# A change to a kernel

A Trainium2 kernel in Tile. Each change is traced through the code before it is run; then its result is given, and at the end why.

## The reference

~~~python
import math
import jax, jax.numpy as jnp
from jax import lax
import numpy as np
D_MODEL = 2048
BATCH = 1
SEQ = 512
DEPTH = 1
D_MIX = D_MODEL
D_A = D_MIX // 2
D_B = D_MIX - D_A
N_HEADS_A = 8
HD_A = D_A // N_HEADS_A
N_GROUPS_B = 8
CHUNK = 128
CONV_W = 3
EMB_DIM = 33
N_BANDS = (EMB_DIM - 1) // 2
FILTER_ORDER = 64
DECAY_TARGET = 1e-2
FAST_DECAY_PCT = 0.3
SLOW_DECAY_PCT = 1.5
D_FF = 5504
D_IN = 2 * D_A + 3 * D_B
EPS = 1e-6
kernel_name = "hybrid_sgu_hyena_convglu_encoder"
def rms_norm(x, g):
    xf = x.astype(jnp.float32)
    y = xf * lax.rsqrt(jnp.mean(xf * xf, axis=-1, keepdims=True) + EPS)
    return (y * g.astype(jnp.float32)).astype(x.dtype)
def dwconv3(x, w, b):
    xp = jnp.pad(x, ((0, 0), (1, 1), (0, 0)))
    return xp[:, :-2] * w[0] + xp[:, 1:-1] * w[1] + xp[:, 2:] * w[2] + b
def positional_features(L):
    t = jnp.linspace(0.0, 1.0, L, dtype=jnp.float32)[:, None]
    w = (2.0 * math.pi / L) * jnp.arange(L, dtype=jnp.float32)[:, None]
    f = jnp.linspace(1e-4, N_BANDS - 1, N_BANDS, dtype=jnp.float32)[None]
    z = jnp.concatenate([t, jnp.cos(f * w), -jnp.sin(f * w)], axis=-1)
    return z, t
def hyena_filter(L, w1, b1, w2, b2, w3, b3, freq, wout):
    f32 = jnp.float32
    z, t = positional_features(L)
    fr = freq.astype(f32)
    h = jnp.sin(fr * (z @ w1.astype(f32) + b1.astype(f32)))
    h = jnp.sin(fr * (h @ w2.astype(f32) + b2.astype(f32)))
    h = jnp.sin(fr * (h @ w3.astype(f32) + b3.astype(f32)))
    h = h @ wout.astype(f32)
    max_decay = math.log(DECAY_TARGET) / FAST_DECAY_PCT
    min_decay = math.log(DECAY_TARGET) / SLOW_DECAY_PCT
    deltas = jnp.abs(jnp.linspace(min_decay, max_decay, D_B, dtype=f32))
    window = jnp.exp(-t * jnp.concatenate([deltas, deltas])[None])
    h = h * window
    h_fwd, h_bwd = h[:, :D_B], h[:, D_B:]
    k = jnp.concatenate([h_fwd, jnp.zeros((1, D_B), f32), h_bwd[:0:-1]], axis=0)
    l1 = jnp.sum(jnp.abs(k), axis=0, keepdims=True)
    return k / (l1 + EPS)
def bidir_long_conv(v, k):
    L = v.shape[1]
    V = jnp.fft.rfft(v.astype(jnp.float32), n=2 * L, axis=1)
    K = jnp.fft.rfft(k, n=2 * L, axis=0)
    return jnp.fft.irfft(V * K[None], n=2 * L, axis=1)[:, :L]
def setup_inputs(seed: int = 0) -> dict:
    key = jax.random.key(seed)
    ks = jax.random.split(key, 32)
    def nrm(k, shape, scale):
        return jax.random.normal(k, shape, jnp.float32) * scale
    def gain(k, shape):
        return 1.0 + 0.02 * jax.random.normal(k, shape, jnp.float32)
    Dp = DEPTH
    return {
        "x": nrm(ks[0], (BATCH, SEQ, D_MODEL), 1.0),
        "norm1_g": gain(ks[1], (Dp, D_MODEL)),
        "w_in": nrm(ks[2], (Dp, D_MODEL, D_IN), D_MODEL ** -0.5),
        "sgu_norm_g": gain(ks[3], (Dp, D_A)),
        "sgu_w": nrm(ks[4], (Dp, N_HEADS_A, CHUNK, CHUNK), CHUNK ** -0.5),
        "sgu_b": gain(ks[5], (Dp, N_HEADS_A, CHUNK)),
        "hy_conv_w": nrm(ks[6], (Dp, CONV_W, 3 * D_B), CONV_W ** -0.5),
        "hy_conv_b": nrm(ks[7], (Dp, 3 * D_B), 0.02),
        "hy_f_w1": nrm(ks[8], (Dp, EMB_DIM, FILTER_ORDER), EMB_DIM ** -0.5),
        "hy_f_b1": nrm(ks[9], (Dp, FILTER_ORDER), 0.1),
        "hy_f_w2": nrm(ks[10], (Dp, FILTER_ORDER, FILTER_ORDER), FILTER_ORDER ** -0.5),
        "hy_f_b2": nrm(ks[11], (Dp, FILTER_ORDER), 0.1),
        "hy_f_w3": nrm(ks[12], (Dp, FILTER_ORDER, FILTER_ORDER), FILTER_ORDER ** -0.5),
        "hy_f_b3": nrm(ks[13], (Dp, FILTER_ORDER), 0.1),
        "hy_f_freq": gain(ks[14], (Dp, FILTER_ORDER)),
        "hy_f_wout": nrm(ks[15], (Dp, FILTER_ORDER, 2 * D_B), FILTER_ORDER ** -0.5),
        "hy_d_skip": nrm(ks[16], (Dp, D_B), 1.0),
        "outnorm_a_g": gain(ks[17], (Dp, D_A)),
        "outnorm_b_g": gain(ks[18], (Dp, D_B)),
        "w_out": nrm(ks[19], (Dp, D_MIX, D_MODEL), D_MIX ** -0.5),
        "norm2_g": gain(ks[20], (Dp, D_MODEL)),
        "ffn_w_up": nrm(ks[21], (Dp, D_MODEL, 2 * D_FF), D_MODEL ** -0.5),
        "ffn_dw_w": nrm(ks[22], (Dp, CONV_W, D_FF), CONV_W ** -0.5),
        "ffn_dw_b": nrm(ks[23], (Dp, D_FF), 0.02),
        "ffn_w_down": nrm(ks[24], (Dp, D_FF, D_MODEL), D_FF ** -0.5),
        "final_g": gain(ks[25], (D_MODEL,)),
    }
def reference(x, norm1_g, w_in, sgu_norm_g, sgu_w, sgu_b, hy_conv_w, hy_conv_b,
              hy_f_w1, hy_f_b1, hy_f_w2, hy_f_b2, hy_f_w3, hy_f_b3, hy_f_freq,
              hy_f_wout, hy_d_skip, outnorm_a_g, outnorm_b_g, w_out, norm2_g,
              ffn_w_up, ffn_dw_w, ffn_dw_b, ffn_w_down, final_g):
    B, L, _ = x.shape
    n_chunks = L // CHUNK
    for l in range(DEPTH):
        h = rms_norm(x, norm1_g[l])
        p = h @ w_in[l]
        a_u = p[..., :D_A]
        a_v = p[..., D_A:2 * D_A]
        b_in = p[..., 2 * D_A:]
        zu = jax.nn.gelu(a_u, approximate=False)
        zv = rms_norm(jax.nn.gelu(a_v, approximate=False), sgu_norm_g[l])
        zv = zv.reshape(B, n_chunks, CHUNK, N_HEADS_A, HD_A)
        s = jnp.einsum('hij,bcjhd->bcihd', sgu_w[l], zv)
        s = s + sgu_b[l].T[None, None, :, :, None]
        y_a = zu * s.reshape(B, L, D_A)
        b_c = dwconv3(b_in, hy_conv_w[l], hy_conv_b[l])
        bx0 = b_c[..., :D_B]
        bx1 = b_c[..., D_B:2 * D_B]
        bv = b_c[..., 2 * D_B:]
        k = hyena_filter(L, hy_f_w1[l], hy_f_b1[l], hy_f_w2[l], hy_f_b2[l],
                         hy_f_w3[l], hy_f_b3[l], hy_f_freq[l], hy_f_wout[l])
        u = bv * bx1
        yc = bidir_long_conv(u, k).astype(x.dtype) + u * hy_d_skip[l]
        y_b = bx0 * yc
        merged = jnp.concatenate([rms_norm(y_a, outnorm_a_g[l]),
                                  rms_norm(y_b, outnorm_b_g[l])], axis=-1)
        x = x + merged @ w_out[l]
        h = rms_norm(x, norm2_g[l])
        gv = h @ ffn_w_up[l]
        g = dwconv3(gv[..., :D_FF], ffn_dw_w[l], ffn_dw_b[l])
        val = gv[..., D_FF:]
        x = x + (jax.nn.gelu(g, approximate=False) * val) @ ffn_w_down[l]
    return rms_norm(x, final_g)
_first_inputs = setup_inputs
def setup_inputs(seed=0):
    import zlib
    import numpy as np
    out = dict(_first_inputs(seed))
    spreads = {}
    factors = {'sgu_norm_g': 7.714,
     'sgu_b': 7.231,
     'hy_conv_b': 2.989,
     'hy_f_b1': 7.845,
     'hy_f_b2': 7.543,
     'hy_f_b3': 5.288,
     'hy_f_freq': 8.0,
     'outnorm_a_g': 5.229,
     'outnorm_b_g': 5.114,
     'norm2_g': 4.725,
     'ffn_dw_b': 6.721,
     'final_g': 2.728}
    for name, (base, spread) in spreads.items():
        noise = np.random.default_rng([zlib.crc32(name.encode()), seed]).standard_normal(out[name].shape)
        drawn = base * np.exp(spread * noise) if base else spread * noise
        out[name] = __import__('jax').numpy.asarray(drawn.astype(out[name].dtype))
    for name, factor in factors.items():
        out[name] = (out[name] * factor).astype(out[name].dtype)
    return out
_narrow_inputs = setup_inputs
def setup_inputs(seed=0):
    out = dict(_narrow_inputs(seed))
    wider = {'sgu_norm_g': 4.72, 'sgu_b': 4.7, 'outnorm_a_g': 3.3, 'outnorm_b_g': 3.33, 'final_g': 3.07}
    for name, times in wider.items():
        mean = out[name].mean()
        out[name] = (mean + times * (out[name] - mean)).astype(out[name].dtype)
    return out
_drawn_inputs = setup_inputs
def setup_inputs(seed=0):
    import zlib
    import numpy as np
    out = dict(_drawn_inputs(seed))
    spreads = {}
    factors = {}
    for name, (base, spread) in spreads.items():
        noise = np.random.default_rng([zlib.crc32(name.encode()), seed]).standard_normal(out[name].shape)
        drawn = base * np.exp(spread * noise) if base else spread * noise
        out[name] = __import__('jax').numpy.asarray(drawn.astype(out[name].dtype))
    for name, factor in factors.items():
        out[name] = (out[name] * factor).astype(out[name].dtype)
    return out
~~~

## The kernel

This version passes the check below. Parts that the changes do not touch are left out, as marked.

~~~python
import math
from contextlib import ExitStack
from itertools import chain
import numpy as np
import concourse.bass as bass
import concourse.tile as tile
from concourse import mybir
from concourse.masks import make_identity
from concourse._compat import with_exitstack
F32 = mybir.dt.float32
F32R = mybir.dt.float32r
AF = mybir.ActivationFunctionType
ALU = mybir.AluOpType
P = 128
D = 2048
L = 512
NT = L // P
KD = D // P
DA = 1024
CB = 1024
DFF = 5504
# ... lines 22 to 26 left out
CC = 256
NCC = CB // CC
QUARTER = {0: ("11", 0, 0), 1: ("12", 0, 1), 2: ("22", 1, 1), 4: ("21", 1, 0)}
# ... lines 30 to 33 left out
KS = 8
# ... lines 35 to 41 left out
def encoder_kernel(ctx: ExitStack, tc: tile.TileContext, a: dict, out: bass.AP):
    nc = tc.nc
    ACT, DVE, POOL, PE, SP = nc.scalar, nc.vector, nc.gpsimd, nc.tensor, nc.sync
    def f32(ap):
        return ap.bitcast(F32)
    def pool(name, side=None, space=None, stack=None):
        kw = dict(name=name, bufs=1, reuse_waits="tile")
        if side:
            kw["side"] = side
        if space:
            kw["space"] = space
        return (stack or ctx).enter_context(tc.tile_pool(**kw))
    psum = pool("psum", space=bass.MemoryType.PSUM)
    def bank(name):
        return psum.tile([P, 512], F32, tag="mm", name=name, bufs=4)
    def sbank(name):
        return psum.tile([P, 512], F32, tag="sd", name=name, bufs=4)
    const = pool("const")
    wp = pool("wp")
    dram = pool("dram", space=bass.MemoryType.DRAM)
    w_in, w_out = a["w_in"][0], a["w_out"][0]
    w_up, w_dn = a["ffn_w_up"][0], a["ffn_w_down"][0]
    groups = [(j, min(4, NFF - j)) for j in range(0, NFF, 4)]
    last = len(groups) - 1
    plan = []
    def plan_proj(src, c0, nf):
        plan.extend((src, k0, 2, c0, nf * P) for k0 in range(0, KD, 2))
    ffn_order = []
    for gi in range(len(groups)):
# ... lines 71 to 77 stand in the diff
            ffn_order += U
            for n, r in zip(((0, 2, 3, 2), (2, 2, 1, 2), (1, 2, 1, 3))[2 if half and gi == last else half], R):
                ffn_order += [r] + S[:n]
                S = S[n:]
    ffn_order += [("L", k0, q) for q in range(4) for k0 in range(0, groups[last][1], 2)]
    for c0 in (0, 512, DA, DA + 512):
        plan_proj(w_in, c0, 4)
    for g in range(2):
        plan_proj(w_in, 3 * CB + g * 512, 4)
        plan_proj(w_in, 4 * CB + g * 512, 4)
    for g in range(2):
        plan_proj(w_in, 2 * CB + g * 512, 4)
    for half in range(2):
        for q in range(4):
            plan.extend((w_out, half * 8 + k0, 2, q * 512, 512) for k0 in range(0, 8, 2))
    for e in ffn_order:
        if e[0] == "R":
            _, kind, gi, k0 = e
            j0, nf = groups[gi]
            plan.append((w_up, k0, 2, (0 if kind == "gate" else DFF) + j0 * P, nf * P))
        else:
            plan.append(e)
    raws, split_units = {}, {}
    st_ = {"dma": 0, "pre": 0, "split": 0, "use": 0}
    def load_raw(key):
        src, k0, nk, c0, n = key
        raw = wp.tile([P, 2, 512], F32, tag="raw", name="raw", bufs=3)
        rows = src[k0 * P : (k0 + nk) * P, c0 : c0 + n].rearrange("(k p) c -> p k c", p=P)
        if st_["dma"] == 0:
            for k in range(nk):
                SP.dma_start(raw[:, k : k + 1, :n], rows[:, k : k + 1, :])
        else:
            SP.dma_start(raw[:, :nk, :n], rows)
        return raw
    def exact_pair(hi, lo, src, eng=DVE):
        ACT.copy(hi, src)
        eng.tensor_tensor(lo, src, f32(hi), ALU.subtract)
# ... lines 115 to 117 left out
    def load(i):
        e = plan[i]
        if e[0] in ("S", "U"):
            key, u = e[:3], e[3]
            if u in QUARTER:
                name, ks, dh = QUARTER[u]
                raw = special["raw"]()
                if e[0] == "S":
                    j0, q = groups[e[1]][0], e[2] + 2 * dh
                    rows = w_dn[j0 * P : (j0 + 4) * P, q * 512 : (q + 1) * 512]
                    SP.dma_start(raw, rows.rearrange("(k s p) c -> p s k c", s=2, p=P)[:, ks])
                else:
                    j0, nf = groups[e[2]]
                    c0 = (0 if e[1] == "gate" else DFF) + (j0 + 2 * dh) * P
                    n = min(2, nf - 2 * dh) * P
                    rows = w_up[: KS * P, c0 : c0 + n].rearrange("(j s p) c -> p s j c", s=2, p=P)[:, ks]
                    r4 = by_four(raw)
                    if n < 256:
                        POOL.memset(r4[:, :, n:], 0.0)
                    SP.dma_start(r4[:, :, :n], rows)
                sraws[key, name] = raw
        elif e[0] == "L":
            _, k0, q = e
            raws[i] = load_raw((w_dn, groups[last][0] + k0, min(2, groups[last][1] - k0), q * 512, 512))
# ... lines 142 to 147 left out
    def prepare_to(n):
        while st_["pre"] < min(n, len(plan)):
            i = st_["pre"]
            dma_to(i + 1)
            if plan[i][0] in ("S", "U"):
# ... lines 153 to 158 left out
    def split_to(n):
        while st_["split"] < min(n, len(plan)):
            i = st_["split"]
            prepare_to(i + 1)
            raw = raws.pop(i)
            if plan[i][0] == "L":
                hi, lo, nk = special["last"](*plan[i][1:])
                exact_pair(hi, lo, raw[:, :nk, :])
            else:
                nk, n_ = (2, 512) if plan[i][0] in ("S", "U") else (plan[i][2], plan[i][4])
                hi = wp.tile([P, 2, 512], F32R, tag="hi", name="hi", bufs=3)
                lo = wp.tile([P, 2, 512], F32R, tag="lo", name="lo", bufs=3)
                if i == 0:
                    for k in range(nk):
                        exact_pair(hi[:, k, :n_], lo[:, k, :n_], raw[:, k, :n_])
                else:
                    exact_pair(hi[:, :nk, :n_], lo[:, :nk, :n_], raw[:, :nk, :n_])
            split_units[i] = (hi, lo)
            st_["split"] += 1
    def next_unit(key, between=None):
        i = st_["use"]
        if isinstance(key[0], str):
            assert plan[i] == key, (i, key, plan[i])
        else:
            assert plan[i][1:] == key[1:] and plan[i][0] is key[0], (i, key)
        prepare_to(i + 3)
        if between:
            between()
        split_to(i + 3)
        dma_to(i + 4)
        st_["use"] += 1
        return split_units.pop(i)
    def drain(gen):
        for _ in gen:
# ... lines 193 to 202 left out
    hH = Apool.tile([P, KD, L], F32R, name="hH")
    hL = Apool.tile([P, KD, L], F32R, name="hL")
# ... lines 205 to 207 left out
    cols1 = const.tile([P, KD + 4], F32, name="cols1")
    ACT.dma_start(cols1, a["cols"][:, : KD + 4])
    fcol = cols1[:, KD:]
# ... lines 211 to 216 left out
    xq = [xpool.tile([P, 4, L], F32, tag="xq", name="xq", bufs=4) for _ in range(4)]
    def load_x(k, n):
        SP.dma_start(xq[k // 4][:, k % 4 : k % 4 + n, :], a["xT"][:, k : k + n, :])
# ... lines 220 to 242 left out
    def rsqrt(r, ss, n):
        DVE.tensor_scalar(r, ss, 1.0 / n, EPS, ALU.mult, ALU.add)
        POOL.tensor_tensor(r, r, nhalf.broadcast_to(list(r.shape)), ALU.pow)
    def rms_col(acc, n, name):
        nt = acc.shape[-1] // P
        o = sbank("mc")
# ... lines 249 to 253 left out
    def row_of(r, name, nt=NT):
        o = sbank("mr")
# ... lines 256 to 258 left out
        ACT.copy(row[:, : nt * P], o[:, : nt * P])
        return row
    def square_into(acc, src, tmp, first, eng=None):
        if first:
            ACT.activation(acc, src, AF.Square)
        else:
            ACT.activation(tmp, src, AF.Square)
            (eng or POOL).tensor_tensor(acc, acc, tmp, ALU.add)
    def split_scaled(h, l, src, g):
        ACT.activation(h, src, AF.Copy, scale=g)
        DVE.scalar_tensor_tensor(l, src, g, f32(h), ALU.mult, ALU.subtract)
# ... lines 270 to 274 left out
    def load_xn(n):
        for i in range(len(xn), n):
            xn.append(xpool.tile([P, D // 2], F32, tag="xn", name="xn", bufs=2))
# ... lines 278 to 283 left out
    khat_d = dram.tile([NCC, P, 4 * 2 * CC], F32, name="khat_d")
# ... lines 285 to 293 left out
    def mlp_mm(i):
        hp = sbank("hp")
# ... lines 296 to 299 left out
    def mlp_sin(hp, i):
        n_ = hp.shape[0]
        s = fm.tile([P, L], F32, tag="s", name="s", bufs=1)[:n_, :]
        DVE.tensor_scalar(s, hp, fcol[:n_, i : i + 1], fcol[:n_, 3:4], ALU.add, ALU.mult)
        n = fm.tile([P, L], F32, tag="n", name="n", bufs=1)[:n_, :]
        DVE.tensor_scalar(n, s, 1.0 / TWO_PI, MAGIC, ALU.mult, ALU.add)
        DVE.tensor_scalar(n, n, MAGIC, None, ALU.subtract)
        for c in (C1, C2, C3):
            DVE.scalar_tensor_tensor(s, n, -c, s, ALU.mult, ALU.add)
# ... lines 309 to 311 left out
        hcur.append(h)
    h3 = fm.tile([P, L], F32R, name="h3")
    h0 = fm.tile([P, P], F32R, name="h0")
    def mlp_out():
        h = hcur[-1]
        t = fm.tile([P, L], F32R, name="h3t")
        ACT.copy(t, h)
        ACT.copy(h3[:FO, :], h[:FO, :])
        DVE.tensor_tensor(h3[FO:, :], h[FO:, :], f32(t[FO:, :]), ALU.subtract)
        DVE.tensor_copy(h0, f32(h3[:, :P]))
        DVE.tensor_scalar(h0[:, 0:1], f32(h0[:, 0:1]), 0.0, None, ALU.mult)
    def load_pair(H, Lo, raw, src, eng=ACT):
        eng.dma_start(raw, src)
        return lambda: exact_pair(H, Lo, raw)
    def forward_mm(cs, tab, rH, rL):
        Hs, Ls = tab
        res = []
        for half in range(2):
            o = sbank("fw")
            ov = o.rearrange("p (m c) -> p m c", m=2)
            for m in range(2):
                r = 2 * half + m
                mm3(ov[:, m, :], Hs[:, r, cs, :], Ls[:, r, cs, :], rH[:, r, :], rL[:, r, :], True, True)
            res.append(o)
        return res
    def butterfly(G, U, T):
        DVE.tensor_tensor(G[:, 0, :, 0, :], U[:, :, 0, :], U[:, :, 1, :], ALU.add)
        DVE.tensor_tensor(G[:, 1, :, 0, :], U[:, :, 0, :], U[:, :, 1, :], ALU.subtract)
        DVE.tensor_tensor(G[:, 0, 0, 1, :], T[:, 0, 0, :], T[:, 1, 1, :], ALU.subtract)
        DVE.tensor_tensor(G[:, 0, 1, 1, :], T[:, 1, 0, :], T[:, 0, 1, :], ALU.add)
        DVE.tensor_tensor(G[:, 1, 0, 1, :], T[:, 0, 0, :], T[:, 1, 1, :], ALU.add)
# ... lines 343 to 345 left out
    tab_pair = load_pair(tabH, tabL, fm.tile([P, 4, 2, P], F32, name="traw"), a["fwd"], SP)
    SP.dma_start(cols, a["cols"])
    def filter_pieces(tab):
# ... lines 349 to 360 left out
        def norm(c, ab):
            lp = sbank("lp")
# ... lines 363 to 365 left out
            DVE.tensor_scalar(rr, lp[:, 0:2], EPS, None, ALU.add)
            DVE.reciprocal(rr, rr)
            DVE.tensor_scalar(rr, rr, 1.0 / 512.0, None, ALU.mult)
# ... lines 369 to 374 left out
        for c in range(NCC):
            hh = []
            for d in range(2):
                h = fp.tile([P, NT, CC], F32, tag=f"h{d}", name=f"h{d}", bufs=1)
                for half in range(2):
                    o = sbank("fh")
                    ov = o.rearrange("p (m c) -> p m c", m=2)
                    for m in range(2):
                        tt = half * 2 + m
# ... lines 384 to 386 left out
                    hs = slice(half * 2, half * 2 + 2)
                    DVE.tensor_tensor(h[:, hs, :], ov, win[:, hs, :], ALU.mult)
                hh.append(h)
# ... lines 390 to 394 left out
            U = fp.tile([P, 2, 2, CC], F32, tag="U", name="U", bufs=1)
            T = fp.tile([P, 2, 2, CC], F32, tag="T", name="T", bufs=1)
# ... lines 397 to 453 left out
    def projA(src, c0, nf, done, rhs=None):
        ps = four("pa", nf) if rhs else [bank("pa") for _ in range(nf)]
        for k0 in range(0, KD, 2):
            hi, lo = next_unit((src, k0, 2, c0, nf * P))
            for kk in range(2):
                k = k0 + kk
                bh, bl = rhs(k) if rhs else (hH[:, k, :], hL[:, k, :])
                for f in range(nf):
                    fs_ = slice(f * P, (f + 1) * P)
# ... lines 463 to 483 left out
    def projB(g):
        ps = [bank("pv") for _ in range(NT)]
        for k0 in range(0, KD, 2):
            hi, lo = next_unit((w_in, k0, 2, DA + g * 512, 512))
# ... lines 488 to 622 left out
    def sgu_pieces():
        rv = const.tile([P, NT], F32, name="rv")
        DVE.tensor_tensor(rv, ssv[:, :, 0], ssv[:, :, 1], ALU.add)
        rsqrt(rv, rv, DA)
        acc_a = const.tile([P, L], F32, tag="acc", name="acc_a", bufs=1)
        def zsplit(h):
# ... lines 629 to 633 left out
            for t in range(NT):
                DVE.scalar_tensor_tensor(
                    zL[:, t, :], zs[t], rv[:, t : t + 1], f32(zH[:, t, :]), ALU.mult, ALU.subtract
# ... lines 637 to 642 left out
        for h in range(NH):
            if h + 1 < NH:
                z.append(zsplit(h + 1))
            zH, zL = z[h]
            obs = []
            for half in range(2):
                o = sbank("sg")
                for j in range(2):
                    t = half * 2 + j
                    dst = o[:, j * 256 : (j + 1) * 256]
                    PE.matmul(dst, zH[:, t, :], w2[:, h, :, :], start=True, stop=False)
                    PE.matmul(dst, zL[:, t, :], w2[:, h, :, :], start=False, stop=True)
                obs.append(o.rearrange("p (t w i) -> p t w i", t=2, w=2))
            st = mp.tile([P, NT, P], F32, tag="t0", name="st", bufs=3)
            for half in range(2):
                tl = mp.tile([P, 2, P], F32, tag="tl", name="tl", bufs=2)
                ACT.copy(tl, obs[half][:, :, 1, :])
                DVE.tensor_tensor(st[:, half * 2 : half * 2 + 2, :], obs[half][:, :, 0, :], tl, ALU.add)
            sbb = sb[:, h, :].unsqueeze(1).broadcast_to([P, NT, P])
            DVE.scalar_tensor_tensor(st, st, col("sgu", h), sbb, ALU.mult, ALU.add)
            ya = au[h]
            POOL.tensor_tensor(ya, ya, st.rearrange("p t i -> p (t i)"), ALU.mult)
# ... lines 665 to 672 left out
        for h in range(NH):
            ya = mp.tile([P, L], F32, tag="t0", name="yan", bufs=3)
            DVE.tensor_tensor(ya, au[h], ra, ALU.mult)
            H = yp.tile([P, L], F32R, tag="yh", name="yh", bufs=8)
            Lo = yl("ylo", F32R)
            split_scaled(H, Lo, ya, col("oa", h))
            yh.append(H)
            ya_l.append(Lo)
# ... lines 681 to 700 left out
    for H, Lo, src in (
# ... lines 702 to 704 left out
    ):
        split = load_pair(H, Lo, wp.tile(list(H.shape), F32, tag="raw", name="raw", bufs=3), src)
# ... lines 707 to 714 left out
    kp = pool("keep", side="right", stack=keep)
    xas = [kp.tile([P, 4, L], F32, tag=f"xa{i}", name=f"xa{i}", bufs=1) for i in range(2)]
    xbs = [kp.tile([P, 2, L], F32, tag="xb", name="xb", bufs=4) for i in range(4)]
# ... lines 718 to 720 left out
    dp = pool("long", side="right", stack=ds_)
    tab = (tabH, tabL)
    def out_group(half, q, ys, done):
        ps = [(sbank if half and q % 2 else bank)("po") for _ in range(4)]
        for k0 in range(0, 8, 2):
            hi, lo = next_unit((w_out, half * 8 + k0, 2, q * 512, 512))
            for kk in range(2):
                k = k0 + kk
                for f in range(4):
                    fs_ = slice(f * P, (f + 1) * P)
                    mm3(ps[f], hi[:, kk, fs_], lo[:, kk, fs_], *ys(k), k == 0, k == 7)
# ... lines 732 to 734 left out
    def done_a(q, ps):
        for f, o in enumerate(ps):
            ACT.copy(xa(4 * q + f), o)
    def quad(tag):
        return dp.tile([P, 2, 2, CC], F32, tag=tag, name=tag, bufs=1)
    def flat(ap):
        return ap.rearrange("p m c -> p (m c)")
    def spl(name):
        return dp.tile([P, 4, CC], F32R, tag="spl", name=name, bufs=4)
# ... lines 744 to 746 left out
    def load_kh(c):
        kh = dp.tile([P, 2, 2, 2 * CC], F32, tag="kh", name="kh", bufs=1)
        SP.dma_start(kh.rearrange("p i s c -> p (i s c)"), khat_d[c])
        conv[c] = {"kh": kh}
    def turn(c):
        H, Lo = spl("uH"), spl("uL")
        for i in range(2):
            o = sbank("ut")
# ... lines 755 to 757 left out
            cs = slice(i * P, (i + 1) * P)
            exact_pair(H[:, :, cs], Lo[:, :, cs], ov)
        conv[c]["u"] = (H, Lo)
    def forward(c):
        conv[c]["b"] = [forward_mm(cs, tab, *conv[c]["u"]) for cs in range(2)]
    def products(c):
        bs = conv[c].pop("b")
        G = dp.tile([P, 2, 2, 2, CC], F32, tag="G", name="G", bufs=1)
        U, T = quad("U"), quad("T")
        for cs in range(2):
            ACT.copy(flat(G[:, 1, cs]), bs[cs][1])
        for cs in range(2):
            DVE.tensor_tensor(flat(U[:, cs]), bs[cs][0], flat(G[:, 1, cs]), ALU.add)
            DVE.tensor_tensor(flat(T[:, cs]), bs[cs][0], flat(G[:, 1, cs]), ALU.subtract)
        butterfly(G, U, T)
        conv[c]["G"] = (G, U, T)
    def products2(c):
        (G, U, T), kh = conv[c].pop("G"), conv[c]["kh"]
# ... lines 776 to 778 left out
        p1, p2 = (t.rearrange("p i m c -> p i (m c)") for t in (U, T))
        DVE.tensor_tensor(p1, vr, kr, ALU.mult)
        DVE.tensor_tensor(p2, vi, ki, ALU.mult)
        DVE.tensor_tensor(vr, vr, ki, ALU.mult)
        DVE.tensor_tensor(vi, vi, kr, ALU.mult)
        DVE.tensor_tensor(p1, p1, p2, ALU.subtract)
        DVE.tensor_tensor(vr, vr, vi, ALU.add)
        conv[c]["Y"] = (G, U, T)
    def spectra(c, par):
        G, U, T = conv[c]["Y"]
        r0, r1_, i0, i1 = flat(U[:, 0]), flat(U[:, 1]), flat(G[:, 0, 0]), flat(G[:, 1, 0])
        S, op = ((T, ALU.add), (U, ALU.subtract))[par]
        H, Lo = spl("sH"), spl("sL")
        DVE.tensor_tensor(flat(S[:, 0]), r0, r1_, op)
        DVE.tensor_tensor(flat(S[:, 1]), i0, i1, op)
        exact_pair(H, Lo, S.rearrange("p s m c -> p (s m) c"))
        conv[c].setdefault("inv", []).append((H, Lo))
    def inverse(c, par):
        if par == 0:
            conv[c]["o"] = [sbank("iv") for _ in range(2)]
        sH, sL = conv[c]["inv"][par]
        for i in range(2):
            cs = slice(i * P, (i + 1) * P)
            o = conv[c]["o"][i].rearrange("p (q e m) -> p e q m", q=2, e=2)
            for n in range(4):
                mm3(
                    o[:, par],
                    sH[:, n, cs], sL[:, n, cs], invH[:, par * 4 + n, :], invL[:, par * 4 + n, :],
                    n == 0, n == 3,
                )
    def finish(c):
        Dt, St = quad("T"), quad("U")
        for i in range(2):
# ... lines 812 to 814 left out
            DVE.scalar_tensor_tensor(du, conv[c]["o"][i], rl1[:, ct : ct + 1], du, ALU.mult, ALU.add)
            DVE.tensor_tensor(du, du, x0[ct], ALU.mult)
            H, Lo = ut("ybH", F32R), xt("ybL", F32R)
            g = col("ob", ct)
            ACT.activation(pairs(H), eo(du), AF.Copy, scale=g)
            DVE.scalar_tensor_tensor(pairs(Lo), eo(du), g, f32(pairs(H)), ALU.mult, ALU.subtract)
            yb[ct] = (H, Lo)
            if ct == 0:
                ACT.activation(pairs(acc_b), eo(du), AF.Square)
            else:
                sq = flat(St[:, i])
                ACT.activation(pairs(sq), eo(du), AF.Square)
                DVE.tensor_tensor(acc_b, acc_b, sq, ALU.add)
        conv.pop(c)
# ... lines 829 to 856 left out
    def h2_tiles(pl, q):
        return pl.tile([P, 4, L], F32R, name=f"h2H{q}"), pl.tile([P, 4, L], F32R, name=f"h2L{q}")
    h2 = []
    def done_b(q, ps):
        ts_ = []
        for f, o in enumerate(ps):
            t = bo.tile([P, L], F32, tag="ev", name="tb", bufs=4)
            DVE.tensor_tensor(t, o, rbs[0], ALU.mult)
            ts_.append(t)
        for f, t in enumerate(ts_):
            x_ = xa(4 * q + f)
            POOL.tensor_tensor(t, t, res[q][:, f, :], ALU.add)
            DVE.tensor_tensor(x_, x_, t, ALU.add)
    res = []
    def load_res():
        q = len(res)
        t = bo.tile([P, 4, L], F32, tag="res", name="res", bufs=1)
        SP.dma_start(t, a["xT"][:, 4 * q : 4 * q + 4, :])
        res.append(t)
    def seven(v, H, Lo, s1):
        v = v.rearrange("p (k s) l -> p s k l", s=2)
        a11, a12, a21, a22 = (v[:, s, :, h * 256 : (h + 1) * 256] for h in range(2) for s in range(2))
        def hi(u, src):
            ACT.copy(H[:, u], src)
        def lo(u, src):
            DVE.tensor_tensor(Lo[:, u], src, f32(H[:, u]), ALU.subtract)
        def first():
            for u, src in ((0, a11), (4, a12), (6, a22)):
                hi(u, src)
            DVE.tensor_tensor(s1, a21, a22, ALU.add)
            DVE.tensor_tensor(a21, a11, a21, ALU.subtract)
            lo(0, a11)
        def second():
            hi(1, s1)
            hi(5, a21)
            for u, src in ((4, a12), (6, a22), (1, s1), (5, a21)):
                lo(u, src)
        def third():
            DVE.tensor_tensor(s1, s1, a11, ALU.subtract)
            hi(3, s1)
            DVE.tensor_tensor(a12, a12, s1, ALU.subtract)
            hi(2, a12)
            lo(3, s1)
            lo(2, a12)
        return [first, second, third]
    def by_two(t):
        return t.rearrange("p (k l) -> p k l", k=2)
# ... lines 904 to 906 left out
    def squares(q, new):
        if not ss2s:
            ss2s.append(const.tile([P, L], F32, tag="acc", name="ss2", bufs=1))
        for k in range(4 * q, 4 * q + 4):
            square_into(ss2s[0], xa(k), new(), k == 0)
    def norm2(q, hq, s1, new):
        if q < 2:
            for f in range(4):
                ACT.activation(hq[:, f, :], xa(4 * q + f), AF.Copy, scale=col("norm2", 4 * q + f))
            steps = seven(hq, *hc[q], s1)
        else:
            H, Lo = h2[q]
            steps = [
                lambda k=k: split_scaled(H[:, k % 4, :], Lo[:, k % 4, :], xa(k), col("norm2", k))
                for k in range(4 * q, 4 * q + 4)
            ]
        return steps + [lambda: squares(q, new)]
    ybk = lambda k: yb[k]
    main = chain(*[out_group(1, q, ybk, done_b) for q in range(4)])
    pos = [0]
    go_to(1)
    spectra(NCC - 1, 1)
    go_to(2)
    inverse(NCC - 1, 0)
    go_to(3)
    inverse(NCC - 1, 1)
    finish(NCC - 1)
    ds_.close()
    ts_k.close()
    bo = pool("bo", stack=left)
# ... lines 937 to 943 stand in the diff
    go_to(7)
    rbs.append(row_of(rbc[0], "rbb"))
# ... lines 946 to 960 stand in the diff
        step()
    go_to(32)
    left.close()
    A3 = pool("A3", side="right", stack=a2s)
    h2.append(h2_tiles(A3, 3))
    hc.append(hc_tiles(A3, 1))
    fst = ExitStack()
    ff = pool("ffn", stack=fst)
# ... lines 969 to 979 stand in the diff
    def hk(k):
        H, Lo = h2[k // 4]
        return H[:, k % 4, :], Lo[:, k % 4, :]
    def turn_x(k):
        o = sbank("xt")
# ... lines 985 to 991 stand in the diff
            k0 = k % 4 - (n - 1)
            for t in range(NT):
                SP.dma_start(
                    xd[q, t].rearrange("p (k c) -> p k c", k=4)[:, k0 : k0 + n], w[:, :, t * P : (t + 1) * P]
                )
    ps_of, begun = {}, set()
    gg, sums = {}, {}
    tmp = []
    def conv_pieces(gi):
        j0, nf = groups[gi]
        g = gg[gi]
        def times(f):
            DVE.tensor_tensor(g[:, f, :], g[:, f, :], r2[0], ALU.mult)
        def conv(f):
            w0, w1, w2_, b = (col(*n(j0 + f)) for n in fw)
            e, d = g[:, f, :], tmp[f % 2]
            ACT.activation(d, e, AF.Identity, bias=b, scale=w1)
            if f + 1 < nf:
                times(f + 1)
            DVE.scalar_tensor_tensor(d[:, 1:L], e[:, : L - 1], w0, d[:, 1:L], ALU.mult, ALU.add)
            DVE.scalar_tensor_tensor(d[:, : L - 1], e[:, 1:L], w2_, d[:, : L - 1], ALU.mult, ALU.add)
            ACT.activation(e, d, AF.Gelu)
            POOL.tensor_tensor(e, e, r2[0], ALU.mult)
        def start():
            times(0)
            conv(0)
        return [start] + [lambda f=f: conv(f) for f in range(1, nf)]
    def gate_out(gi):
        gg[gi] = kp.tile([P, 4, L], F32, tag="xa0", name="gg", bufs=1)
        sm = sums.pop(("gate", gi))
        for f, o in enumerate(ps_of.pop(("gate", gi))):
            DVE.tensor_tensor(gg[gi][:, f, :], sm[:, f, :], o, ALU.add)
        pieces.extend(conv_pieces(gi))
    def value_out(gi):
        while pieces:
            piece()
        g, sm = gg[gi], sums.pop(("value", gi))
        for f, o in enumerate(ps_of.pop(("value", gi))):
            DVE.tensor_tensor(sm[:, f, :], sm[:, f, :], o, ALU.add)
# ... lines 1031 to 1042 stand in the diff
        return ps_of[kind, gi]
    def fresh(*bank_):
        new = bank_ not in begun
        begun.add(bank_)
        return new
    def outlet(kind, gi, done):
        if done:
            posts.append(lambda: (gate_out if kind == "gate" else value_out)(gi))
    def regular(e, hook=None):
        _, kind, gi, k0 = e
        j0, nf = groups[gi]
        hi, lo = next_unit((w_up, k0, 2, (0 if kind == "gate" else DFF) + j0 * P, nf * P), flush)
        ps = banks_of(kind, gi)
        end = gi > 0 or kind == "value"
        for kk in range(2):
            k = k0 + kk
            for f in range(nf):
                fs_ = slice(f * P, (f + 1) * P)
                bh, bl = hk(k)
                mm3(ps[f], hi[:, kk, fs_], lo[:, kk, fs_], bh, bl, fresh(kind, gi, f), end and k == KD - 1, True)
            if hook:
                hook(k)
        outlet(kind, gi, end and k0 == KD - 2)
    def upper(e):
        _, kind, gi, u = e
# ... lines 1068 to 1076 stand in the diff
            chains[kind, "ab"[u]] = by_two(sbank("u" + "ab"[u]))
        for f in range(2):
            if f >= n2 and u in (1, 2, 5):
                continue
            if u in (0, 3, 5, 1):
                o, new = chains[kind, "b" if u == 1 else "a"][:, f, :], u < 2 and f == 0
            else:
                f_ = f + 2 * (u == 2)
                o, new = ps[f_][:, (first, second)[u == 6]], fresh(kind, gi, f_)
            for j in range(4):
                cs = slice(f * P, (f + 1) * P)
                H, Lo = hc[j // 2]
# ... lines 1089 to 1100 stand in the diff
            posts.append((out_0, out_3, out_5)[(0, 3, 5).index(u)])
# ... lines 1102 to 1124 stand in the diff
                mm3(
# ... lines 1126 to 1132 stand in the diff
        n = k - KS
        if n == 0:
# ... lines 1135 to 1141 stand in the diff
            rows.append(rms_col(ss2s[0], D, "r2c"))
        elif n == 6:
# ... lines 1144 to 1151 stand in the diff
        if e[0] == "S":
# ... lines 1153 to 1161 stand in the diff
    tail = ExitStack()
    lp_ = pool("last", side="right", stack=tail)
    j0, nf = groups[last]
    lH = lp_.tile([P, nf, D], F32R, name="lH")
    lL = lp_.tile([P, nf, D], F32R, name="lL")
    aH = lp_.tile([P, nf, L], F32R, name="laH")
    aL = lp_.tile([P, nf, L], F32R, name="laL")
    ssf = const.tile([P, NT, 4], F32, name="ssf")
    grow = lp_.tile([P, D], F32, name="grow")
    SP.dma_start(grow, a["final_g"].partition_broadcast(P))
    def last_pair(k0, q):
        nk = min(2, nf - k0)
        cs = slice(q * 512, (q + 1) * 512)
        return lH[:, k0 : k0 + nk, cs], lL[:, k0 : k0 + nk, cs], nk
    special["last"] = last_pair
    def last_operands():
        while pieces:
            piece()
        g = gg.pop(last)
        for f in range(nf):
            exact_pair(aH[:, f, :], aL[:, f, :], g[:, f, :])
    fin = {}
    def load_fin(t, q):
        if t not in fin:
            pl, tag = ((lp_, "fin0"), (lp_, "fin1"), (kp, "xa1"), (kp, "xa0"))[t]
            w = pl.tile([P, 4, L], F32, tag=tag, name="fin", bufs=1)
            fin[t] = [w[:, i, :] for i in range(4)]
        SP.dma_start(fin[t][q], xd[q, t])
    for e in units:
# ... lines 1191 to 1193 left out
        if e == ("S", last - 1, 1, 4):
            last_operands()
    def last_out(t, q):
        o = ps_of.pop(("last", t, q))
        x_ = fin[t][q]
        DVE.tensor_tensor(x_, x_, o, ALU.add)
        ACT.activation(tmp[q % 2], x_, AF.Square, accum_out=ssf[:, t, q : q + 1])
        if (t, q) != (NT - 1, 3):
            DVE.tensor_tensor(x_, x_, grow[:, q * 512 : (q + 1) * 512], ALU.mult)
    def last_mm(t, q, k):
        if k == 0:
            ps_of["last", t, q] = (sbank if (q + t) % 2 else bank)("pl")
        cs = slice(q * 512, (q + 1) * 512)
        ts_ = slice(t * P, (t + 1) * P)
        mm3(ps_of["last", t, q], aH[:, k, ts_], aL[:, k, ts_], lH[:, k, cs], lL[:, k, cs], k == 0, k == nf - 1)
    def leave(t):
        r = const.tile([P, NT], F32, tag="rc", name="r3", bufs=3)
        DVE.tensor_reduce(r[:, 1:2], ssf[:, t, :], mybir.AxisListType.X, ALU.add)
        rsqrt(r[:, 0:1], r[:, 1:2], D)
        for q in range(4):
            x_ = fin[t][q]
            if q == 3 and t == NT - 1:
                DVE.scalar_tensor_tensor(x_, x_, r[:, 0:1], grow[:, 3 * 512 :], ALU.mult, ALU.mult)
            elif q == 1 or q == 2:
                ACT.activation(x_, x_, AF.Copy, scale=r[:, 0:1])
            else:
                DVE.tensor_scalar(x_, x_, r[:, 0:1], None, ALU.mult)
        for q in (0, 1, 3, 2):
            SP.dma_start(out[t * P : (t + 1) * P, q * 512 : (q + 1) * 512], fin[t][q])
# ... lines 1223 to 1225 left out
    for q in range(4):
        for k0 in range(0, nf, 2):
            next_unit(("L", k0, q), flush)
# ... lines 1229 to 1233 left out
        posts.extend(lambda t=t, q=q: last_out(t, q) for t in range(2))
    for t in range(2, NT):
        for q in range(4):
            for k in range(nf):
                last_mm(t, q, k)
            flush()
            if q < 2 and t == 2:
                leave(q)
            elif t == 3 and q == 1:
# ... lines 1243 to 1248 left out
def shape_constants():
# ... lines 1250 to 1257 left out
    lo, hi = math.log(1e-2) / 1.5, math.log(1e-2) / 0.3
    deltas = np.abs(np.linspace(lo, hi, CB, dtype=np.float32))
# ... lines 1260 to 1270 left out
_VECS = [
    ("norm1", "norm1_g"), ("norm2", "norm2_g"), ("sgu", "sgu_norm_g"), ("oa", "outnorm_a_g"),
# ... lines 1273 to 1275 left out
_SIZES = {
    "norm1": D, "norm2": D, "sgu": DA, "oa": DA, "ob": CB, "dskip": CB, "cb": 3 * CB, "cw": 9 * CB,
# ... lines 1278 to 1281 left out
for _n, _ in _VECS:
# ... lines 1283 to 1287 left out
def laid_out(inputs, zT):
# ... lines 1289 to 1291 left out
    g["xT"] = np.ascontiguousarray(x.T.reshape(KD, P, L).transpose(1, 0, 2))
    cols = [np.asarray(inputs[n]).reshape(-1, P).T for _, n in _VECS]
# ... lines 1294 to 1301 left out
def kernel(**inputs):
# ... lines 1303 to 1307 left out
    given = laid_out(inputs, tables.pop("zT"))
    given.update(tables)
    for name, v in given.items():
        arrays[f"in_{name}"] = v
        aps[name] = nc.dram_tensor(f"in_{name}", v.shape, mybir.dt.from_np(v.dtype), kind="ExternalInput").ap()
    out = nc.dram_tensor("out_0", (L, D), F32, kind="ExternalOutput").ap()
# ... lines 1314 to 1317 left out
~~~

## The check

Each version is built for the chip and then run in the instruction-level simulator with its race detector on. The run must end, and the outputs must be finite and agree with the reference within bounds. A version can fail by a data race, a semaphore race, a deadlock, NaN or inf, wrong values, a read of memory that it has not written, or a refusal by the build. The simulator fills memory that was never written with NaN and refuses most reads of bytes that still belong to an earlier tile. Tile gives a tile its slot at its first write; tiles of one tag take their slots in the order in which the code first writes them, while other ready work may be reordered; a deadlock over slots is found when the kernel is built. The race detector takes semaphore waits and drains, with what follows from them, as order. Queue order serves between TensorE's matmuls and transposes, except in the row-tile case below; on another engine it does not order a compute instruction's write after an earlier compute instruction's read, whatever the distance. It also counts as data races, when nothing orders them, two engines on one PSUM bank and 32-partition quadrant, reads included; two matmuls from different row tiles of one tiling mode into one bank and quadrant; and two Pool instructions in which different Q7 cores both read or both write the same 16 partitions, the cores being counted from each operand's start partition. A wait on an engine's compute instruction covers its earlier compute instructions. Most reads of SBUF or PSUM bytes last written under another tensor's name are refused, padding included.

## Change 1, to the kernel above

~~~diff
--- before.py
+++ after.py
@@ -71,7 +71,7 @@
         for half, kind in enumerate(("gate", "value")):
             R = [("R", kind, gi, k0) for k0 in range(KS, KD, 2)]
             U = [("U", kind, gi, u) for u in range(7)]
-            S = [("S", gi - 1, half, u) for u in range(7)] if gi else []
+            S = [("S", gi - 1, half, u) for u in (0, 1, 2, 3, 5, 4, 6)] if gi else []
             if gi == 0:
                 ffn_order += U + R if half else R + U
                 continue
@@ -937,7 +937,7 @@
     a2s = ExitStack()
     A2 = pool("A2", side="right", stack=a2s)
     hc.append(hc_tiles(A2, 0))
-    h2.extend((None, None))
+    hq0 = A2.tile([P, 4, L], F32, tag="q2", name="hq0", bufs=1)
     load_res()
     go_to(5)
     rbc.append(rms_col(acc_b, 1024, "rbc"))
@@ -946,15 +946,14 @@
     def new_ev():
         return bo.tile([P, L], F32, tag="ev", name="sq2", bufs=4)
     go_to(10)
-    hq0 = bo.tile([P, 4, L], F32, tag="res", name="hq0", bufs=1)
+    load_res()
     for n, step in enumerate(norm2(0, hq0, by_two(new_ev()), new_ev)):
         step()
         go_to(11 + n)
-    load_res()
+    h2.extend((None, None, (A2.tile([P, 4, L], F32R, tag="q2", name="h2H2", bufs=1), A2.tile([P, 4, L], F32R, name="h2L2"))))
     go_to(18)
     load_res()
     squares(1, new_ev)
-    h2.append(h2_tiles(A2, 2))
     go_to(26)
     load_res()
     for step in norm2(2, None, None, new_ev):
@@ -969,11 +968,14 @@
     fw = (lambda i: ("fw", i), lambda i: ("fw", NFF + i), lambda i: ("fw", 2 * NFF + i), lambda i: ("fb", i))
     r2, sets = [], {}
     xd = dram.tile([4, NT, P, 512], F32, name="xd")
+    shared = dram.tile([2, 2, P, 512], F32, name="shared")
     special["raw"] = lambda: kp.tile([P, 2, 512], F32, tag="xb", name="sraw", bufs=4)
-    posts, pieces = [], []
+    posts, later, pieces = [], [], []
     def flush():
         while posts:
             posts.pop(0)()
+        posts.extend(later)
+        later.clear()
     def piece():
         if pieces:
             pieces.pop(0)()
@@ -985,7 +987,10 @@
         q, x_ = k // 4, xa(k)
         for t in range(NT):
             PE.transpose(o[:, t * P : (t + 1) * P], x_[:, t * P : (t + 1) * P], ident)
-        ACT.copy(x_, o)
+        if k % 3:
+            ACT.copy(x_, o)
+        else:
+            DVE.tensor_copy(x_, o)
         w = xas[q] if k < 8 else xbs[k // 2 - 4]
         n = w.shape[1]
         if k % n == n - 1:
@@ -1031,12 +1036,12 @@
         nf = groups[gi][1]
         for f in range(0, nf, 2):
             fs_ = slice(f, min(f + 2, nf))
-            DVE.tensor_tensor(g[:, fs_, :], g[:, fs_, :], sm[:, fs_, :], ALU.mult)
-        if gi < last:
-            H = ff.tile([P, 7, 2, 256], F32R, tag="aH", name="aH", bufs=1)
-            Lo = ff.tile([P, 7, 2, 256], F32R, tag="aL", name="aL", bufs=1)
-            sets[gi] = (H, Lo)
-            pieces.extend(seven(gg.pop(gi), H, Lo, by_two(tmp[0])))
+            later.append(lambda fs_=fs_: DVE.tensor_tensor(g[:, fs_, :], g[:, fs_, :], sm[:, fs_, :], ALU.mult))
+    def operands(gi):
+        H = ff.tile([P, 7, 2, 256], F32R, tag="aH", name="aH", bufs=1)
+        Lo = ff.tile([P, 7, 2, 256], F32R, tag="aL", name="aL", bufs=1)
+        sets[gi] = (H, Lo)
+        return seven(gg.pop(gi), H, Lo, by_two(tmp[0]))
     def banks_of(kind, gi):
         if (kind, gi) not in ps_of:
             ps_of[kind, gi] = [bank("pa") for _ in range(groups[gi][1])]
@@ -1068,9 +1073,6 @@
         nf = groups[gi][1]
         hi, lo = (by_four(w) for w in next_unit(e, flush))
         ps = banks_of(kind, gi)
-        if u == 0:
-            sums[kind, gi] = kp.tile([P, 4, L], F32, tag="xa1", name="sums", bufs=1)
-        sm = sums[kind, gi]
         n2 = nf - 2
         first, second = slice(0, 256), slice(256, 512)
         if u in (0, 1):
@@ -1089,12 +1091,15 @@
                 end = j == 3
                 mm3(o, hi[:, j, cs], lo[:, j, cs], H[:, u, j % 2, :], Lo[:, u, j % 2, :], new and j == 0, end, True)
         def out_0():
+            sm = sums[kind, gi] = kp.tile([P, 4, L], F32, tag="xa1", name="sums", bufs=1)
             ACT.copy(sm[:, :2, first], chains[kind, "a"])
         def out_3():
+            sm = sums[kind, gi]
             x_ = sm[:, 2:nf, first]
             ACT.copy(x_, chains[kind, "a"][:, :n2])
             DVE.tensor_tensor(x_, x_, chains[kind, "b"][:, :n2], ALU.add)
         def out_5():
+            sm = sums[kind, gi]
             ACT.copy(sm[:, :2, second], chains[kind, "a"])
             DVE.tensor_tensor(sm[:, 2:nf, second], sm[:, :n2, second], chains[kind, "b"][:, :n2], ALU.add)
         if u in (0, 3, 5):
@@ -1102,23 +1107,37 @@
         outlet(kind, gi, gi == 0 and kind == "gate" and u == 6)
     chains = {}
     CHAIN = "aeeagcc"
-    OUTS = ([(0, 0)], [(1, 1)], [(0, 1)], [(0, 1), (1, 0), (1, 1)], [(0, 0)], [(1, 1)], [(1, 0)])
-    def down_out(dp, u):
-        st = ff.tile([P, 2, 512], F32, tag="cs", name="cs", bufs=2)
+    OUTS = ((0, 0), (1, 1), (0, 1), None, (0, 0), (1, 1), (1, 0))
+    def down_out(gi, dp, u):
+        st = ff.tile([P, 2, 512], F32, tag="cs", name="cs", bufs=3)
         for tp in range(2):
             ACT.copy(st[:, tp, :], chains[dp, CHAIN[u]][tp])
-        for th, dh in OUTS[u]:
-            dst = xd[dp + 2 * dh, 2 * th : 2 * th + 2].rearrange("t p c -> p t c")
-            POOL.dma_start(dst, st, accum_op=ALU.add)
+        def quarter(th, dh):
+            return xd[dp + 2 * dh, 2 * th : 2 * th + 2]
+        if u != 3:
+            POOL.dma_start(quarter(*OUTS[u]).rearrange("t p c -> p t c"), st, accum_op=ALU.add)
+            return
+        sh = shared[dp].rearrange("t p c -> p t c")
+        if gi == 0:
+            SP.dma_start(sh, st)
+        else:
+            POOL.dma_start(sh, st, accum_op=ALU.add)
+        if gi == last - 1:
+            for th, dh in ((0, 1), (1, 0), (1, 1)):
+                POOL.dma_start(
+                    quarter(th, dh).rearrange("t p c -> (t p) c"), shared[dp].rearrange("t p c -> (t p) c"),
+                    accum_op=ALU.add, max_dma_last_dim=512,
+                )
     def strassen(e):
         _, gi, dp, u = e
+        hi, lo = next_unit(e, flush)
         H, Lo = sets[gi]
         if u == 0:
             for c in "ea":
                 chains[dp, c] = [sbank("s" + c) for _ in range(2)]
-        elif u in (4, 5):
-            chains[dp, CHAIN[u]] = [sbank("s" + CHAIN[u]) for _ in range(2)]
-        hi, lo = next_unit(e, flush)
+        elif u == 5:
+            for c in "gc":
+                chains[dp, c] = [sbank("s" + c) for _ in range(2)]
         for tp in range(2):
             ts_ = slice(tp * P, (tp + 1) * P)
             for k in range(2):
@@ -1126,7 +1145,7 @@
                     chains[dp, CHAIN[u]][tp], H[:, u, k, ts_], Lo[:, u, k, ts_], hi[:, k, :], lo[:, k, :],
                     k == 0 and u not in (2, 3, 6), k == 1, True,
                 )
-        posts.append(lambda: down_out(dp, u))
+        posts.append(lambda: down_out(gi, dp, u))
     def new_sq():
         return ff.tile([P, L], F32, tag="aL", name="sq2", bufs=1)
     def first_hook(k):
@@ -1135,7 +1154,7 @@
             for step in norm2(3, None, None, new_sq):
                 step()
             hq1 = ff.tile([P, 4, L], F32, tag="aH", name="hq1", bufs=1)
-            rows.extend(norm2(1, hq1, by_two(A3.tile([P, L], F32, name="s1")), new_sq)[:3])
+            rows.extend(norm2(1, hq1, ff.tile([P, 2, 256], F32, tag="cs", name="s1", bufs=3), new_sq)[:3])
         elif n < 4:
             rows.pop(0)()
         elif n == 4:
@@ -1144,8 +1163,8 @@
             r2.append(row_of(rows[0], "r2"))
             tmp.append(const.tile([P, L], F32, tag="acc", name="tmp0", bufs=1))
             tmp.append(const.tile([P, L], F32, tag="rb", name="tmp1", bufs=2))
-        for j in (2 * n, 2 * n + 1):
-            turn_x((j + 8) % KD)
+        for j in range((3 * n + 1) // 2, (3 * n + 4) // 2):
+            turn_x(j + 8 if j < 8 else j - 4)
     rows = []
     units = iter(ffn_order)
     for e in units:
@@ -1153,9 +1172,15 @@
             strassen(e)
         elif e[0] == "U":
             upper(e)
+            if e[1:3] == ("gate", 0) and e[3] < 4:
+                turn_x(e[3])
         else:
             regular(e, first_hook if e[1:3] == ("gate", 0) else None)
-        piece()
+            if e[1] == "gate" and e[3] == KS and e[2]:
+                pieces.extend(operands(e[2] - 1))
+                piece()
+        if e[0] != "U":
+            piece()
         if e == ("R", "value", last, KD - 2):
             break
     a2s.close()
~~~

### Trace

1. Hunks in order.
- S order becomes 0,1,2,3,5,4,6.
- `hq0` moves from tag `res` to A2 tag `q2` (bufs 1), shared with `h2H2`; the second `load_res` comes earlier.
- New DRAM tile `shared` [2,2,128,512]; new list `later` in `flush`.
- `turn_x`: VectorE copies out of PSUM when k%3==0.
- `value_out` defers its products; new `operands(gi)` (tags `aH`, `aL`, `tmp[0]`).
- `sums` (tag `xa1`) is created in `out_0`.
- `down_out`: `cs` bufs 2→3; u=3 goes to `shared`, then DRAM→DRAM accumulate into `xd`.
- `strassen`: chains g and c (tag `sd`) are created at u=5, after `next_unit`.
- `s1` moves from A3 to tag `cs`.
- New `turn_x` schedule; `piece()` is skipped after U units.

2. `q2` and `res`. `hq0` is written by `norm2(0)` and last read by `lo(2, a12)` in `third`. `h2H2` is first written in `norm2(2)` after `go_to(26)`, so the single slot is free. `h2` is still [None, None, pair, pair]. `res[1]` now loads at position 10. `norm2(0)` reads `xa(0..3)` there, so `done_b(0)`, the reader of `res[0]`, is already traced. The A2 size stays at hc + 2×8 KiB.

3. S order and `sd` slots (4). CHAIN is a,e,e,a,g,c,c. u0 writes a (2 slots) and u1 writes e (2 slots). `down_out(2)` is flushed in u3's `next_unit` and frees e. `down_out(3)` is flushed no later than u5's `next_unit` and frees a. u5 then writes c and u4 writes g, both into free slots. The start flag `k == 0 and u not in (2, 3, 6)` is set for 5 and 4, and u6 adds onto c. The Trainium skill, "PSUM — Partial Sum Buffer", says a first matmul clears bits only in its own bank, and g is a separate tile, so c's bits survive u4. The next `ua` takes g's slot, freed at u6's flush. From `seven`, H[5]=a11−a21 pairs with B22−B12, so it does not need quarter "21", which loads at u=4. The lines that form the weight combinations (153–158) are left out.

4. Is the product g·sm traced before its readers and before `xa1` is reused?
- gi=0: value R14 posts `value_out`. The flush in gate-1 U0 runs it and moves the products into `posts`; U0 then appends `out_0`. At U1's flush the products run first, then `out_0` creates the new `sums`. The old tile's reads precede the new write.
- gi=5: value ends R14,S4,S6. `value_out` runs at S4's flush and the products at S6's flush.
- gi=last=10 with counts (1,2,1,3): R8,S0,R10,S1,S2,R12,S3,R14, break, then S5,S4,S6. `value_out` runs at S5's flush and the products at S4's flush. `last_operands()` fires after `("S", last - 1, 1, 4)` and reads the multiplied g. The swapped order is what closes this.

5. Are the seven operands ready? `value_out` empties `pieces`. At gate R8 of group gi, `operands(gi-1)` adds three pieces. Two `piece()` calls run `first` and `second`, and R10 runs `third`. With counts (0,2,3,2), S0 follows R10, and `sets[gi]` is read after that. The earlier `aH`/`aL` tiles were last read by S6 of the previous value half (`hq1` and `sq2` for gi=1). `gg` is last read at R10, and the next `gate_out` takes `xa0` at S4's flush. Conv pieces run after S4, S6 and the value R and S units, and any rest would be drained by `while pieces`. `tmp[0]` is used by `seven` and by conv one after the other.

6. `turn_x` coverage. n=0..7 gives j = {0,1},{2},{3,4},{5},{6,7},{8},{9,10},{11}, so k=8..15 and then 4..7. U0..U3 add k=0..3, so all 16 are turned once. The in-place overwrite of `xa(k)` follows `norm2(3)` and the scaled copies of `norm2(1)`, both at n=0 ahead of the loop.
- `xa1`: k=7 leaves at n=7, and `out_0` first writes at U1's flush.
- `xa0`: k=3 leaves after U3, and `gate_out(0)` comes after U6.
- `xb` (4 slots), loads running three units ahead: U0's raw loads at R10, when k=8,9 have left. U1's loads at R12 (k=11 left at n=2). U2's loads at R14 (k=13 left at n=3). U4's loads at U1 (k=15 left at n=4). No load waits on a later-traced turn.
- `sd`: `ua` and `ub` hold 2 slots, so `xt` has 2.
- `DVE.tensor_copy(x_, o)` has one fp32 PSUM input and is the only reader of that bank for that k.

7. `shared`. S groups run 0..9. `SP.dma_start(sh, st)` writes all of `shared[dp]` at gi=0, for dp 0 and 1, before any accumulate. gi=1..9 accumulate from POOL. At gi=9 the sum goes to (0,1), (1,0) and (1,1), the same targets as the old OUTS[3], and addition is linear. Both sides are [256,512] contiguous, since `xd[q, 2th:2th+2]` merges t and p. The Trainium skill, "DMA: Bandwidth & Descriptors", ties accumulation to GpSimd, which is met. It warns that queue order does not order dependent or accumulating DMAs. Both `shared` and `xd` are pool tiles, so Tile draws completion waits between them. `down_out(9,1,3)` is flushed at R14, before any `load_fin` can be traced. On `max_dma_last_dim` the Trainium skill does not say; the rows are 512 elements.

8. `cs` rotation. `s1` is written at n=1 and last read at n=3. The first `st` comes in group 1, so no slot is held across it.

9. Space in the FFN phase, per partition, in bytes: hc 4×14336=57344; `q2`, h2L2 and h2 q3 4×8192=32768; `kp` 32768; `wp` 9×4096=36864; `ff` 28672+12288=40960; `acc` and `rb` 6144. The sum is 206848. The Trainium skill, "SBUF — State Buffer", gives about 208 KiB usable, which leaves about 6,000 for `cols`, `ident` and the small constants. Their sizes are left out, so the total cannot be closed. Net growth is +4096−2048=2048. In the tail, `last` needs 84 KiB in place of the 88 KiB of A2 and A3, so the tail needs less than the FFN phase.

10. Weighing. No printed line shows a certain fault. Two refusals remain possible: the 2 KiB of growth on a tight budget, and the DRAM→DRAM accumulate form. The riskiest new access is `last_operands` reading g after the deferred products. It is closed by the order 5,4 together with `posts.extend(later)`, which puts the products in S4's flush. The forecast is a pass.

Verdict before the run: it passes the check (chance of passing: 74 in 100).

### Result

The version passed the check. It also gave the right result on a Trainium2 chip.

## Why change 1 passed

A near version produced NaN or inf:

~~~text
NonfiniteError: xd_5607 has 32768 nan elements, 50%
~~~

From that version to this one (the hunks that bear on the fault; 6 others are left out):

~~~diff
--- before.py
+++ after.py
@@ -1164,5 +1164,5 @@
             tmp.append(const.tile([P, L], F32, tag="acc", name="tmp0", bufs=1))
             tmp.append(const.tile([P, L], F32, tag="rb", name="tmp1", bufs=2))
-        for j in (3 * n // 2, 3 * n // 2 + 1)[: 2 - n % 2]:
+        for j in range((3 * n + 1) // 2, (3 * n + 4) // 2):
             turn_x(j + 8 if j < 8 else j - 4)
     rows = []
~~~

The easiest place to break was the new `turn_x` schedule. `turn_x` stores to `xd` only under `if k % n == n - 1`, and `down_out` later accumulates into `xd`. By the code, every k in 0..15 must be turned exactly once; by the check, an unwritten block reads as NaN.

`range((3 * n + 1) // 2, (3 * n + 4) // 2)` gives j = 0..11 once each for n = 0..7, hence k = 8..15 and 4..7. `turn_x(e[3])` adds k = 0..3.

The near version's `(3 * n // 2, 3 * n // 2 + 1)[: 2 - n % 2]` gives j = 0,1,1,3,4,4,6,7,7,9,10,10. It skips k = 10, 13, 4, 7 and repeats k = 9, 12, 15, 6. Without k = 13, columns 0..255 of each `xd[3, t]` are never stored: 128×256 = 32768 of 65536 elements, which matches "32768 nan elements, 50%". The message names neither block nor instruction, so this block is likely, not certain. Without k = 7 all of `xd[1]` also stays unwritten; why the message does not report that first is not shown. On a chip the near version would add onto stale bytes (not run).

The trace in hindsight. One clause of step 3 is false: in the last value half, with counts (1,2,1,3), R12 stands between S2 and S3, so `down_out` for u=2 is flushed in R12's `next_unit`, not in u3's; that is earlier, so e is still free in time. Step 6 decided it: its recount of j and k, with all 16 turned once, is right and covers the line on which the near version failed. Step 10 named `last_operands` as the riskiest access instead. The result settles both open doubts: the FFN phase fits despite 2048 more bytes, and the DRAM-to-DRAM accumulate with `max_dma_last_dim=512` builds and gives right values, on the chip too. Five points rested on left-out lines: step 2 (`go_to` and where `done_b(0)` is traced), step 3 (the weight combinations and quarter "21"), step 4 (the loop body that runs S5, S4 and S6 after the break), step 6 (`dma_to`, which sets how far ahead the `xb` loads run) and step 9 (the shape of `hc_tiles` and the constants).

To carry over. When a change respreads per-index work over a loop with integer arithmetic, list the indices for every trip and check that each appears exactly once. Check in particular the indices that trigger a grouped store into a buffer that is later accumulated into.
